# A change to a kernel

A Trainium2 kernel in raw Bass. Each change is traced through the code before it is run; then its result is given, and at the end why.

## The inputs

From the reference program:

~~~python
D_MODEL = 1024
BATCH = 1
SEQ = 256
DEPTH = 2
GRID_W = 64
CTX_LEN = 256
EPS = 1e-6
POOL_WINDOWS = (2, 4, 8, 16)
POOL_GROUPS = 4
POOL_GROUP_DIM = D_MODEL // 16
POOL_WIDTH = POOL_GROUPS * POOL_GROUP_DIM
SGU_CHUNK = 128
SGU_HEADS = 4
SGU_HEAD_DIM = D_MODEL // 16
SGU_WIDTH = SGU_HEADS * SGU_HEAD_DIM
NA_HEAD_DIM = 64
NA_HEADS = D_MODEL // 128
NA_WIDTH = NA_HEADS * NA_HEAD_DIM
NA_KH = 8
NA_KW = 16
ROPE_THETA = 10000.0
N_BRANCH = 3
D_FF = 4 * D_MODEL
P_END = POOL_WIDTH
U_END = P_END + SGU_WIDTH
VS_END = U_END + SGU_WIDTH
Q_END = VS_END + NA_WIDTH
K_END = Q_END + NA_WIDTH
V_END = K_END + NA_WIDTH
PROJ_COLS = V_END + N_BRANCH * D_MODEL
SPLIT_POINTS = (P_END, U_END, VS_END, Q_END, K_END, V_END)
N_MIXERS = 3
D_FF_2 = 4 * D_MODEL
NORM_EPS = 1e-6
ROPE_BASE = 10000.0
A_HEADS = 8
A_DQK = D_MODEL // (2 * A_HEADS)
A_DV = D_MODEL // A_HEADS
A_CHUNK = 128
A_IN = 2 * A_HEADS * A_DQK + A_HEADS * A_DV + D_MODEL + 4 * A_HEADS
SWA_HEADS = 16
def setup_inputs(seed=0):
    out = dict(first_inputs(seed))
    for name, value in second_inputs(seed + 1).items():
        if name != "x":
            out[name + "_2"] = value
    return out
def setup_inputs(seed=0):
    import zlib
    import numpy as np
    out = dict(_drawn_inputs(seed))
    spreads = {}
    factors = {'na_rpb': 7.042,
     'norm_mix_2': 6.592,
     'norm_ffn_2': 4.599,
     'mlstm_head_norm_2': 8.0,
     'swa_sink_2': 8.0,
     'final_norm_2': 2.797}
    for name, (base, spread) in spreads.items():
        noise = np.random.default_rng([zlib.crc32(name.encode()), seed]).standard_normal(out[name].shape)
        drawn = base * np.exp(spread * noise) if base else spread * noise
        out[name] = jnp.asarray(drawn.astype(out[name].dtype))
    for name, factor in factors.items():
        out[name] = (out[name] * factor).astype(out[name].dtype)
    return out
~~~

## The kernel

This version passes the check below. Parts that the changes do not touch are left out, as marked.

~~~python
from contextlib import ExitStack
import numpy as np
import concourse.bass as bass
from concourse import mybir
F32 = mybir.dt.float32
F32R = mybir.dt.float32r
ALU = mybir.AluOpType
ACT = mybir.ActivationFunctionType
AX_X = mybir.AxisListType.X
P = 128
D = 1024
KC = D // P
LAT = 256
CTX = 256
ALL = LAT + CTX
DFF = 4 * D
EPS = 1e-6
NEG = -1e30
GRID = 64
HD = 64
QSCALE = HD ** -0.5
RPB_H, RPB_W = 15, 31
SLOTS = 3
TILE = 2048
MH = 8
MDV = D // MH
V_COND = 0
# ... lines 28 to 30 left out
V_FIN = V_N2 + 4 * KC
# ... lines 32 to 35 left out
A_ROPE, A_MASK = 768, 1280
A_MF = 0
A_SIZE = 2048
# ... lines 39 to 45 stand in the diff
        steps = []
        for i, e in enumerate(tiles):
            st = dict(s=n["s"] if e is not None else None, u=n["u"], units=e or 0, mods=[], modu=None)
            n["s"] += e is not None
            n["u"] += e or 0
            if i >= skip and i % every == 0:
                st["mods"], mods = mods[:per], mods[per:]
                if any(half for _, _, half in st["mods"]):
                    st["modu"] = n["mu"]
                    n["mu"] += 1
            steps.append(st)
        assert not mods
        n["u"] += units
        n["x"] += splits
        ph.update(steps=steps, end=n["u"])
        if kind == "to_h":
# ... lines 62 to 67 stand in the diff
        return [(layer, b, half) for b in range(first, last) for half in range(2)]
    phase("mod0", tiles=(None,) * 4, mods=blocks(0, 0, 4), per=2, layer=0, cols=ALL)
    for layer in range(4):
        block, l = layer // 2, layer % 2
# ... lines 72 to 79 stand in the diff
        if layer == 1:
            phase("load_ctx", block=1)
        if block == 0:
            phase("b1_in", tiles=(nt, 2, nt, 2, 2, 2, 2, 4, 4),
                  mods=blocks(0, 4, 8) if l == 0 else blocks(2, 0, 2), every=1 + l, skip=1, **base)
# ... lines 85 to 115 left out
def build(nc, io):
    plan = make_plan()
    ctx = ExitStack()
    with ctx:
        def sb(name, shape, dtype=F32):
            return ctx.enter_context(nc.sbuf_tensor(name, shape, dtype))
        def sem(name):
            return ctx.enter_context(nc.semaphore(name))
# ... lines 124 to 132 left out
        with nc.sbuf_tensor("af", [P, 16, 512], F32) as af:
# ... lines 134 to 136 left out
        bias = sb("bias", [P, 2, 512])
        with nc.sbuf_tensor("x0_h", [P, 4, 512], F32R) as x0_h, nc.sbuf_tensor("x0_l", [P, 4, 512], F32R) as x0_l:
            pass
        scr = sb("scr", [P, 2, 2, 512])
        pt = sb("pt", [P, 2, 2, 4, P])
# ... lines 142 to 149 stand in the diff
        gain = sb("gain", [P, 2, KC, 2])
        sgub = sb("sgub", [4, 2, P])
        gateb = sb("gateb", [MH, 4])
        sink = sb("sink", [P, 16])
# ... lines 154 to 157 left out
        lnst = sb("lnst", [P, 8])
# ... lines 159 to 161 left out
        PS = ctx.enter_context(nc.psum_tensor("PS", [P, 8, 512], F32))
# ... lines 163 to 178 left out
        G = scr[0:MH, :, :, :].rearrange("p a b n -> p (a b) n")
# ... lines 180 to 183 left out
        msq = af[:, 8:16, :]
# ... lines 185 to 187 left out
        sqb = scr[:, 0, :, :]
        ssum = pt[:, 0, 0, :, :].rearrange("p b n -> p (b n)")
        nrm = scr[:, 1, :, :]
        rs = pt[:, 1, 0, :, :].rearrange("p b n -> p (b n)")
        s_const = sem("const_loaded")
        s_mcsum = sem("mod_block_summed")
        s_mcol = sem("mod_columns_ready")
# ... lines 195 to 197 left out
        s_wh = sem("weights_rounded")
        s_wl = sem("weights_split")
# ... lines 200 to 205 stand in the diff
        s_unit = sem("unit_done")
        s_free = [sem(f"bank_evacuated_{i}") for i in range(4)]
        s_silu = sem("silu_ready")
# ... lines 209 to 215 stand in the diff
        s_pool = sem("pool_step")
        s_ff = sem("hidden_ready")
# ... lines 218 to 225 left out
        s_ptd = sem("probsT_by_dve")
        s_pv = sem("pv_done")
# ... lines 228 to 237 stand in the diff
        s_D = sem("m_decay_args")
        s_A = sem("m_decay_ready")
# ... lines 240 to 243 left out
        s_mt = sem("m_transposed")
        s_mpt = sem("m_probsT_ready")
# ... lines 246 to 252 stand in the diff
        s_hs = sem("m_gated")
        s_out = sem("out_stored")
# ... lines 255 to 259 left out
        def view4(t):
            return t.rearrange("p (k n) -> p k n", k=4)
        def whole(w, c0):
            split_src.append([(lambda t: view8(t), rows(w[:, c0:c0 + 256]))])
        for ph in plan:
# ... lines 265 to 302 left out
            elif ph["name"] == "s_out":
                w = io["swa_w_out_2"][0].rearrange("(g s j d) n -> s d g j n", g=2, s=2, j=4, d=HD)
                for i in range(4):
                    split_src.append([(lambda t, half=half, g=g: view8(t)[HD * half:HD * half + HD, 4 * g:4 * g + 4, :],
                                       w[half, :, g, :, 256 * i:256 * i + 256])
                                      for half in range(2) for g in range(2)])
            else:
# ... lines 310 to 329 stand in the diff
                push_split(0)
        landed, total = [], [0] * SLOTS
        for t, (_, _, parts) in enumerate(stream):
# ... lines 333 to 335 left out
        for ph in plan:
# ... lines 337 to 342 left out
        def raw_slot(eng, t):
            eng.wait_ge(s_slot[t % SLOTS], landed[t])
            return ring[:, t % SLOTS, :]
# ... lines 346 to 350 left out
        def wait_unit(eng, u):
            eng.wait_ge(s_free[u % 4], u // 4 + 1)
# ... lines 353 to 383 left out
        mod_unit_of = {key[:2]: st["modu"] for ph in plan for st in ph["steps"] for key in st["mods"] if key[2]}
        mod_before = {}
        before = None
        for ph in plan:
            for st in ph["steps"]:
# ... lines 389 to 395 stand in the diff
            return 2 if layer % 2 == 0 or b < 4 else 1
        rpb = io["na_rpb"]
        block = ctx.enter_context(nc.Block())
        @block.sync
        def _(sp):
            for dst, src in ((vec[:, :], io["vec"]), (unit[:, :], io["unit"])):
                sp.dma_start(dst, src).then_inc(s_vec, 16)
            sent = [0]
            def send(upto):
# ... lines 405 to 411 stand in the diff
            def load_bias(ph, i):
                hh = ph["heads"][i][1]
                for r in range(4):
                    off = (8 * ph["l"] + hh) * RPB_H * RPB_W + (7 - r) * RPB_W + 15 - (GRID - 1)
                    src = bass.AP(rpb.tensor, rpb.offset + off, [[1, GRID], [RPB_W, 4], [1, GRID]])
                    dst = bias[GRID * (1 - r % 2):GRID * (1 - r % 2) + GRID, hh % 2,
# ... lines 418 to 436 stand in the diff
                    if ph["block"] == 0:
                        l = ph["l"]
                        parts = ((A_SGU, 512, io["sgu_wT"][l]), (A_WP, 256, io["w_pool_bd"][l]),
                                 (A_ROPE, 512, io["rope1"]), (A_MASK, 512, io["na_mask"]))
                        sp.dma_start(win, io["pool_win"].rearrange("p (k g n) -> p k g n", k=2, g=4)).then_inc(s_aux, 16)
# ... lines 442 to 445 left out
                    for off, n, src in parts:
                        sp.dma_start(aux[:, off:off + n], src).then_inc(s_aux, 16)
                elif kind == "attn" and ph["block"] == 0:
                    wait_units(sp, ph["u"])
                    for i in range(8):
                        if i >= 2:
                            sp.wait_ge(s_nm, ph["head"] + i - 1)
# ... lines 453 to 458 left out
                if kind == "mod0":
                    send(split_raw[0] + 1)
            sp.wait_ge(s_fin, 2 * KC)
# ... lines 462 to 468 stand in the diff
            def tile(st):
                pe.wait_ge(s_wl, st["s"] + 1)
                return w_h[:, st["s"] % 2, :], w_l[:, st["s"] % 2, :]
            def bank(u):
# ... lines 473 to 480 left out
            def fm(u, w, c, src, n, ks=range(KC), wait_input=None):
                out = bank(u)[:, 0:n]
                for k in ks:
                    if wait_input is not None:
                        pe.wait_ge(s_xl, wait_input + k + 1)
                    mm = product(out, [view8(x)[:, k, c] for x in w], [x[:, k, 0:n] for x in src],
                                 k == ks[0], k == ks[-1])
                mm.then_inc(s_unit, 1)
            def tokm(u, w, tt, wait_input=None):
                out = bank(u)[:, 0:256]
                for k in range(KC):
                    if wait_input is not None:
                        pe.wait_ge(s_xl, wait_input + k + 1)
                    mm = product(out, [x[:, k, P * tt:P * tt + P] for x in (a_h, a_l)],
                                 [view8(x)[:, k, :] for x in w], k == 0, k == KC - 1)
                mm.then_inc(s_unit, 1)
            def first_tile(st, need, token_major=False, pitch=P):
                w, n_units = tile(st), st["units"]
                outs = [bank(st["u"] + j) for j in range(n_units)]
                for k in range(KC):
                    pe.wait_ge(s_xl, need + k + 1)
                    for j in range(n_units):
                        if token_major:
                            mm = product(outs[j][:, 0:256], [x[:, k, P * j:P * j + P] for x in (a_h, a_l)],
                                         [view8(x)[:, k, :] for x in w], k == 0, k == KC - 1)
                        else:
                            mm = product(outs[j][:, 0:cols], [view8(x)[:, k, pitch * j:pitch * j + P] for x in w],
                                         [x[:, k, 0:cols] for x in (a_h, a_l)], k == 0, k == KC - 1)
# ... lines 509 to 514 stand in the diff
                pe.wait_ge(s_mtile, mod_count[st["mods"][-1]])
                if st["modu"]:
                    pe.wait_ge(s_mcol, st["modu"])
                out = PS[:, 5, 0:8].rearrange("p (c s) -> p c s", s=2)
                for s in range(mod_vectors(st["mods"][-1])):
                    for c in range(4):
                        mm = nc.tensor.matmul(out[:, c, s:s + 1], acc[:, s, P * c:P * c + P], unit[:, 0:1],
                                              start=True, stop=True)
                mm.then_inc(s_mcsum, 1)
            PA, PM = (a_h, a_l), (m_h, m_l)
            for ph in plan:
# ... lines 526 to 538 stand in the diff
                        w, u = tile(st), st["u"]
# ... lines 540 to 545 left out
                elif kind == "rope":
                    wait_units(pe, u)
                    for c in range(ph["chunks"]):
                        src = rope_chunk(ph, c)
                        nc.tensor.matmul(bank(u + c)[:, 0:LAT], rot[:, ph["block"], :], src,
                                         start=True, stop=True).then_inc(s_unit, 1)
# ... lines 552 to 587 left out
                    first_tile(ph["steps"][0], ph["x"] - KC)
# ... lines 589 to 679 left out
                    first_tile(ph["steps"][0], ph["x"] - KC, False, MH)
# ... lines 681 to 698 left out
                elif kind == "m_heads":
# ... lines 700 to 717 left out
                    def turn(b):
# ... lines 719 to 722 left out
                        for k in range(k0, 4):
                            mm = nc.tensor.transpose(PS[:, 4 + b % 2, P * (k - k0):P * (k - k0) + P],
                                                     mbuf(b)[:, 0, P * (k - k0):P * (k - k0) + P], ident[:, :])
                        mm.then_inc(s_mt, 1)
                    def values(b):
# ... lines 728 to 730 left out
                        if qt == 0 and hh >= 2:
                            pe.wait_ge(s_mvar, hh - 1)
                        for k in range(k0, 4):
                            mm = nc.tensor.matmul(PS[:, 6 + hh % 2, P * qt:P * qt + P], mv[:, k, P * hh:P * hh + P],
                                                  pt[:, b % 2, 0, k - k0, :], start=(k == k0), stop=(k == 3))
# ... lines 736 to 742 stand in the diff
                    qk(0)
# ... lines 744 to 757 left out
                    first_tile(ph["steps"][0], ph["x"] - KC)
# ... lines 759 to 767 left out
        def _(act):
            act.wait_ge(s_vec, 32)
            steps = [0]
            def step(ins):
                steps[0] += 1
                ins.then_inc(s_act, 1)
                act.wait_ge(s_act, steps[0])
# ... lines 775 to 780 stand in the diff
                raw = raw_slot(act, split_raw[n])
# ... lines 782 to 784 left out
            def steps_of(ph):
                for i, st in enumerate(ph["steps"]):
                    if st["s"] is not None:
                        round_w(st["s"] + 1)
                    yield i, st, st["u"]
            def round_hidden(ph, g):
# ... lines 791 to 793 left out
                act.wait_ge(s_ff, 32 * ph["layer"] + 4 * (g % 8) + 4)
# ... lines 795 to 798 left out
            for b in range(2):
                c0 = V_COND + b * 2 * KC
                nc.scalar.activation(silu[:, b, :, :].rearrange("p k n -> p (k n)"),
                                     vec[:, c0:c0 + 2 * KC], ACT.Sigmoid).then_inc(s_silu_a, 1)
            for ph in plan:
                kind, u = ph["kind"], ph["u"]
                cols = ph.get("cols")
                if kind == "mod0":
                    round_w(0)
# ... lines 808 to 816 stand in the diff
                    for k in range(KC):
                        act.wait_ge(s_nrm, KC * n0 + k + 1)
                        if ph["final"]:
                            nc.scalar.activation(h[:, k, 0:LAT], nrm[:, k % 2, 0:LAT], ACT.Copy,
                                                 scale=vec[:, V_FIN + KC * b + k:V_FIN + KC * b + k + 1]
                                                 ).then_inc(s_fin, 1)
                            continue
                        for s, c in segs(ph["width"]):
                            ins = nc.scalar.activation(a_h[:, k, c], nrm[:, k % 2, c], ACT.Identity,
                                                       bias=mod[:, ph["layer"] % 2, 24 * which + k, s:s + 1])
                        ins.then_inc(s_xh, 1)
                elif kind == "b1_in":
                    for i, st, u in steps_of(ph):
                        for j in range(st["units"]):
# ... lines 831 to 836 left out
                            elif i in (3, 4):
                                act.wait_ge(s_unit, u + j + 1)
                                nc.scalar.activation(
                                    qT[:, 2 * (i - 3) + j, 0:cols].rearrange("p (q n) -> p q n", n=P)[:, :, ::-1],
                                    PS[:, (u + j) % 4, 0:cols].rearrange("p (q n) -> p q n", n=P), ACT.Copy,
# ... lines 842 to 852 stand in the diff
                            copy_unit(u + c, hid[:, 2 * i + c, 0:cols], slice(0, cols), ACT.Relu)
# ... lines 854 to 936 left out
                elif kind == "m_heads":
                    def decay(b):
                        nk = ALL if b % 4 < 2 else CTX
                        act.wait_ge(s_D, b + 1)
                        nc.scalar.activation(mbuf(b)[:, :, 0:nk], mbuf(b)[:, :, 0:nk], ACT.Exp).then_inc(s_A, 1)
                    def scale(b):
                        x = mbuf(b)[:, 0, 0:ALL if b % 4 < 2 else CTX]
                        act.wait_ge(s_rc, b + 1)
                        nc.scalar.activation(x, x, ACT.Copy, scale=den[:, b % 2, 1, 0:1]).then_inc(s_scaled, 1)
                    def turned(b):
# ... lines 947 to 950 left out
                        nc.scalar.activation(pt[:, b % 2, 0, 0:nk // P, :],
                                             PS[:, 4 + b % 2, 0:nk].rearrange("p (k n) -> p k n", n=P), ACT.Copy
                                             ).then_inc(s_mpt, 1)
                    def head_out(hh):
# ... lines 955 to 962 stand in the diff
                    n = 4 * MH
# ... lines 964 to 986 left out
        def _(dve):
            dve.wait_ge(s_vec, 32)
            steps = [0]
            def step(ins):
                steps[0] += 1
# ... lines 992 to 998 stand in the diff
            def split_w(n):
# ... lines 1000 to 1004 left out
                V.tensor_tensor(w_l[:, n % 2, :], ring[:, split_raw[n] % SLOTS, :], w_h[:, n % 2, :].bitcast(F32),
                                ALU.subtract).then_inc(s_wl, 1)
            def mod_tile(key, st):
                layer, b, half = key
                w = view4(raw_slot(dve, mod_raw[key]))
                if half == 0 and key in mod_before:
                    dve.wait_ge(s_mcsum, mod_before[key] + 1)
                if half:
                    dve.wait_ge(s_mtile, mod_count[key] - 1)
                nv = mod_vectors(key)
                last = [None, None]
                for k in range(4):
                    for v in range(nv):
                        if last[v] is not None:
                            dve.wait_ge(s_dve, last[v])
                        sc = silu[:, layer // 2, 4 * half + k, v:v + 1]
                        if half == 0 and k == 0:
                            ins = V.tensor_scalar(acc[:, v, :], w[:, k, :], sc, None, ALU.mult)
                        else:
                            ins = V.scalar_tensor_tensor(out=acc[:, v, :], in0=w[:, k, :], scalar=sc,
                                                         in1=acc[:, v, :], op0=ALU.mult, op1=ALU.add)
                        if k == 3 and v == nv - 1:
                            ins.then_inc(s_mtile, 1)
                        else:
                            steps[0] += 1
                            last[v] = steps[0]
                            ins.then_inc(s_dve, 1)
            def mod_columns(st):
                if st["modu"] is None:
                    return
                layer, b, _ = st["mods"][-1]
# ... lines 1036 to 1044 stand in the diff
                    vg = (V_N1, V_N2)[which]
                    step(ins)
                    out = gain[:, which, :, 0:nv]
                    step(V.tensor_scalar(out, m[:, 24 * which + 8:24 * which + 16, 0:nv], 1.0, None, ALU.add))
                    ins = V.tensor_tensor(out, out, vec[:, vg + KC * layer:vg + KC * layer + KC]
                                          .unsqueeze(2).broadcast_to([P, KC, nv]), ALU.mult)
                ins.then_inc(s_mcol, 1)
            def steps_of(ph):
                for i, st in enumerate(ph["steps"]):
                    for key in st["mods"]:
                        mod_tile(key, st)
                    if st["s"] is not None:
                        split_w(st["s"] + 1)
                    yield i, st, st["u"]
                    mod_columns(st)
            def rest_x(n, lo, x, hi):
                dve.wait_ge(s_xh, n + 1)
                V.tensor_tensor(lo, x, hi.bitcast(F32), ALU.subtract).then_inc(s_xl, 1)
            for b in range(2):
# ... lines 1064 to 1082 stand in the diff
                                dve.wait_ge(s_xl, ph["x"] + k - 1)
                            if ph["final"]:
                                V.tensor_tensor(nrm[:, k % 2, 0:w], h[:, k, 0:w], rs[:, 0:w], ALU.mult
                                                ).then_inc(s_nrm, 1)
                                return
                            for s, c in segs(w):
                                ins = V.scalar_tensor_tensor(out=nrm[:, k % 2, c], in0=h[:, k, c],
# ... lines 1090 to 1094 left out
                    for k in range(KC):
                        if ph["final"]:
                            dve.wait_ge(s_fin, KC * ph["block"] + k + 1)
                        else:
                            dve.wait_ge(s_xh, ph["x"] + k + 1)
                            for s, c in segs(w):
                                ins = V.scalar_tensor_tensor(
# ... lines 1102 to 1104 left out
                            ins.then_inc(s_xl, 1)
                        scaled(k + 2)
                elif kind == "b1_in":
                    for i, st, u in steps_of(ph):
# ... lines 1109 to 1111 left out
                        if i == 4:
                            for tt in range(cols // P):
                                wait_unit(dve, ph["steps"][2]["u"] + tt)
                                x = vs_tm[:, tt, :]
                                step(V.reduce_sum(lnst[:, 0:1], x, AX_X))
                                step(V.tensor_scalar(lnst[:, 1:2], lnst[:, 0:1], 1.0 / 256, None, ALU.mult))
# ... lines 1118 to 1129 stand in the diff
                    dve.wait_ge(s_aux, AUX_LANDED[ph["layer"]])
                    wait_units(dve, u)
# ... lines 1132 to 1228 left out
                elif kind == "merge":
                    def rest_y(c):
                        rest_x(ph["x"] + c, m_l[:, c, 0:cols], yT[:, c, 0:cols], m_h[:, c, 0:cols])
                    for i, st, u in steps_of(ph):
                        g = i % 4 - 1
                        for c in range(2 if g >= 0 else 0):
# ... lines 1235 to 1237 left out
                            if g == 0:
                                ins = V.tensor_tensor(y, x, gt, ALU.mult)
                            else:
                                step(V.tensor_tensor(x, x, gt, ALU.mult))
                                ins = V.tensor_tensor(y, y, x, ALU.add)
# ... lines 1243 to 1250 left out
                elif kind == "to_h":
                    dve.wait_ge(s_mcol, mod_unit_of[ph["layer"], 2 * ph["gate"] + 1] + 1)
                    for i, st, u in steps_of(ph):
                        for j in range(st["units"]):
                            c = (2 * i + j) if ph["src"] != "ff" else 4 * (i // 8) + j
                            dve.wait_ge(s_unit, u + j + 1)
                            for s, cc in segs(cols):
                                ins = V.scalar_tensor_tensor(
                                    out=h[:, c, cc], in0=PS[:, (u + j) % 4, cc],
# ... lines 1260 to 1265 stand in the diff
                elif kind == "m_in":
                    def scan_rows(d):
# ... lines 1268 to 1271 left out
                        if d == 0:
                            parts = (slice(LAT, ALL), slice(0, LAT))
                            last = (slice(ALL - 1, ALL), None)
                        else:
                            parts = (slice(ALL - 1, LAT - 1, -1), slice(LAT - 1, None, -1))
                            last = (slice(LAT, LAT + 1), None)
# ... lines 1278 to 1287 left out
                        ins = V.tensor_tensor(B, B, M, ALU.add)
# ... lines 1289 to 1314 left out
                elif kind == "m_heads":
# ... lines 1316 to 1318 left out
                    def args(b, d):
                        hh, qt = b // 4, b % 4
                        c0 = 0 if qt < 2 else LAT
# ... lines 1322 to 1326 left out
                        ins = V.scalar_tensor_tensor(out=mbuf(b)[:, d, 0:nk], in0=PS[:, d, c0:ALL],
                                                     scalar=tm[:, 0, qt, hh, d:d + 1],
# ... lines 1329 to 1342 stand in the diff
                    n = 4 * MH
                    for b in range(2):
                        args(b, 0)
                        args(b, 1)
                    for b in range(n):
# ... lines 1348 to 1362 left out
                        V.reciprocal(rc, rc).then_inc(s_rc, 1)
                        if b + 2 < n:
                            args(b + 2, 1)
# ... lines 1366 to 1373 stand in the diff
                            k = b // 4 - 2
                            rest_x(ph["x"] + k, a_l[:, k, :], hs[:, k, :], a_h[:, k, :])
# ... lines 1376 to 1382 stand in the diff
                elif kind == "s_in":
                    for i, st, u in steps_of(ph):
# ... lines 1385 to 1389 left out
        @block.gpsimd
        def _(pool):
            pool.wait_ge(s_const, CONST)
# ... lines 1393 to 1407 stand in the diff
                    nc.gpsimd.tensor_tensor(ssum[:, c], x, x, ALU.mult).then_inc(s_pool, 1)
                    return
                steps[0] += 1
# ... lines 1411 to 1421 stand in the diff
                pool.wait_ge(s_xh, x0 + g + 1)
                if g:
                    pool.wait_ge(*hidden_free(ph, g))
                hi, lo = (x[:, :, 0:cols] for x in hidden_pair(g))
                nc.gpsimd.tensor_tensor(lo, hid[:, 4 * (g % 8):4 * (g % 8) + 4, 0:cols],
                                        hi.bitcast(F32), ALU.subtract).then_inc(s_xl, 1)
            def gated(hh):
                pool.wait_ge(s_hn, hh + 1)
                nc.gpsimd.tensor_tensor(hs[:, hh, :], hs[:, hh, :], sigo[:, hh, :], ALU.mult).then_inc(s_hs, 1)
            for ph in plan:
# ... lines 1432 to 1438 left out
                elif kind == "ff1":
                    for i in range(32):
                        wait_unit(pool, ph["steps"][i // 2]["u"] + i % 2)
                        x = hid[:, i, 0:cols]
                        nc.gpsimd.tensor_tensor(x, x, x, ALU.mult).then_inc(s_ff, 1)
                        if i == 27:
                            rest_hidden(ph, 0)
                elif kind == "to_h" and ph["src"] == "ff":
                    for g in range(1, 16):
                        rest_hidden(ph, g)
                        if ph["layer"] == 1 and g < 9:
# ... lines 1450 to 1456 stand in the diff
                elif kind == "attn":
                    def mask_bias(i):
# ... lines 1459 to 1461 left out
                        nc.gpsimd.tensor_tensor(b, b, aux[:, A_MASK:A_MASK + 512], ALU.add).then_inc(s_bias, 1)
                    if ph["block"] == 0:
                        pool.wait_ge(s_aux, AUX_LANDED[ph["layer"]])
                        for i in range(8):
                            mask_bias(i)
                elif kind == "m_heads":
                    for hh in range(MH):
                        pool.wait_ge(s_mo, hh + 1)
                        nc.gpsimd.tensor_tensor(msq[:, hh, :], hs[:, hh, :], hs[:, hh, :], ALU.mult).then_inc(s_msq, 1)
                        if hh:
                            gated(hh - 1)
                    gated(MH - 1)
# ... lines 1474 to 1481 stand in the diff
        for j in range(HD // 2):
            lo, hi = base + 2 * j, base + 2 * j + 1
            rot[hi, 0, lo] = -1.0
# ... lines 1485 to 1546 left out
    io, sent = {}, {}
# ... lines 1548 to 1550 left out
        io[name] = nc.dram_tensor(f"in_{name}", x.shape, F32, kind="ExternalInput").ap()
# ... lines 1552 to 1555 left out
~~~

## The check

Each version is built for the chip and then run in the instruction-level simulator with its race detector on. The run must end, and the outputs must be finite and agree with the reference within bounds. A version can fail by a data race, a semaphore race, a deadlock, NaN or inf, wrong values, a read of memory that it has not written, or a refusal by the build. The simulator fills memory that was never written with NaN and refuses most reads of bytes that still belong to an earlier tile.

## Change 1, to the kernel above

~~~diff
--- before.py
+++ after.py
@@ -39,7 +39,7 @@
 def make_plan():
     phases = []
     hunits = []
-    n = dict(s=0, u=0, x=0, norm=0, head=0, mu=0, final=0, y=0)
+    n = dict(s=0, u=0, x=0, norm=0, sq=0, sq7=0, head=0, mu=0, final=0, y=0)
     def phase(kind, tiles=(), units=0, mods=(), per=1, every=1, skip=0, splits=0, **kw):
         ph = dict(kind=kind, norm=n["norm"], head=n["head"], x=n["x"], y=n["y"], u=n["u"], mu=n["mu"], **kw)
         mods = list(mods)
@@ -62,6 +62,10 @@
             hunits[:] = [st["u"] + c for st in steps for c in range(st["units"])]
         if kind == "norm":
             ph["hunits"] = list(hunits)
+            ph["squares"] = {0: "first", 5: "switch"}.get(n["norm"], "layer")
+            ph["sq"], ph["sq7"] = n["sq"], n["sq7"]
+            n["sq"] += ph["squares"] != "switch"
+            n["sq7"] += ph["squares"] == "layer"
         phases.append(ph)
         return ph
     def blocks(layer, first, last):
@@ -72,8 +76,6 @@
         cols = ALL if l == 0 else LAT
         nt = cols // P
         base = dict(layer=layer, block=block, l=l, cols=cols)
-        if layer == 0:
-            phase("load_ctx", block=0)
         phase("aux", **base)
         phase("norm", final=False, which=0, width=ALL, splits=KC, **base)
         n["norm"] += 1
@@ -142,8 +144,9 @@
         aux = sb("aux", [P, A_SIZE])
         rot = sb("rot", [P, 2, P])
         ident = sb("ident", [P, P])
-        ones = sb("ones", [P, P])
-        unit = sb("unit", [P, 2])
+        unit = sb("unit", [P, 4])
+        mean_d = unit[:, 1:2].broadcast_to([P, P])
+        mean_head = unit[:, 2:3].broadcast_to([P, P])
         vec = sb("vec", [P, V_END])
         silu = sb("silu", [P, 2, KC, 2])
         mod = sb("mod", [P, 2, 48, 2])
@@ -200,6 +203,7 @@
         s_xh = sem("input_rounded")
         s_xl = sem("input_split")
         s_mtile = sem("mod_tile_used")
+        s_mtpe = sem("mod_tile_multiplied")
         s_fin = sem("final_norm_written")
         s_ctxld = sem("context_loaded")
         s_aux = sem("tables_loaded")
@@ -209,7 +213,11 @@
         s_silu_a = sem("silu_sigmoid")
         s_sq = sem("square_sum_ready")
         s_sqm = sem("mean_square_done")
-        s_std = sem("std_ready")
+        s_rstd = sem("inverse_deviation_ready")
+        s_sq7 = sem("last_square_ready")
+        s_sqctx = sem("context_square_sum_ready")
+        s_sqlat = sem("latent_squares_ready")
+        s_sqp = sem("latent_squares_summed")
         s_nrm = sem("normed_ready")
         s_dve = sem("dve_step")
         s_act = sem("act_step")
@@ -228,10 +236,10 @@
         s_o = sem("attn_out_ready")
         s_y = sem("gated_branch_added")
         s_sgu = sem("sgu_normed")
-        s_lnv = sem("ln_var")
-        s_lns = sem("ln_std")
         s_ga = sem("gate_exp")
         s_gd = sem("gate_rows_ready")
+        s_lnv = sem("sgu_variance_ready")
+        s_lns = sem("sgu_inverse_deviation_ready")
         s_gr = sem("guard_ready")
         s_rows = sem("m_decay_rows_ready")
         s_qk = sem("m_qk_done")
@@ -246,7 +254,6 @@
         s_mpv = sem("m_pv_done")
         s_mo = sem("m_out_ready")
         s_msq = sem("m_squares")
-        s_mrs = sem("m_var_sqrt")
         s_mms = sem("m_mean_square")
         s_mvar = sem("m_variance")
         s_hn = sem("m_normed")
@@ -310,20 +317,29 @@
                 for i in range(4):
                     whole(io["w_o"][l] if ph["name"] == "w_o" else io["mlstm_w_out_2"][0], 256 * i)
         stream, split_raw, mod_raw = [], {}, {}
-        def push_mods(st):
-            for key in st["mods"]:
+        by_pe = [(0, b, half) for b in (0, 2) for half in range(2)]
+        def push_mods(mods):
+            for key in mods:
                 layer, b, half = key
                 w = io["w_mod" if layer < 2 else "ada_w_2"][layer % 2]
                 mod_raw[key] = len(stream)
-                stream.append(("mod", len(mod_raw),
+                if key not in by_pe:
+                    what, count = "mod", 1 + sum(x[0] == "mod" for x in stream)
+                elif half:
+                    what, count = "mod_pe_end", b + 1
+                else:
+                    what, count = "mod_pe", b // 2 + 1
+                stream.append((what, count,
                                [(lambda t: view4(t), rows(w[512 * half:512 * half + 512, 512 * b:512 * b + 512]))]))
         def push_split(s):
             if s < len(split_src):
                 split_raw[s] = len(stream)
                 stream.append(("split", s + 1, split_src[s]))
+        push_mods([(0, b + up, half) for b in (0, 2) for half in range(2) for up in (1, 0)])
         for ph in plan:
             for st in ph["steps"]:
-                push_mods(st)
+                if ph["kind"] != "mod0":
+                    push_mods(st["mods"])
                 if st["s"] is not None:
                     push_split(st["s"] + 1)
             if ph["kind"] == "mod0":
@@ -389,7 +405,7 @@
                 for key in st["mods"]:
                     if key[2] == 0 and before is not None:
                         mod_before[key] = before
-                if st["modu"] is not None:
+                if st["modu"] is not None and st["mods"][-1] not in by_pe:
                     before = st["modu"]
         def mod_vectors(key):
             layer, b, _ = key
@@ -405,7 +421,7 @@
                 for t in range(sent[0], upto):
                     if t >= SLOTS:
                         what, count, _ = stream[t - SLOTS]
-                        sp.wait_ge(s_wl if what == "split" else s_mtile, count)
+                        sp.wait_ge(dict(split=s_wl, mod=s_mtile, mod_pe=s_mtpe, mod_pe_end=s_mcsum)[what], count)
                     for put, src in stream[t][2]:
                         sp.dma_start(put(ring[:, t % SLOTS, :]), src).then_inc(s_slot[t % SLOTS], 16)
                 sent[0] = max(sent[0], upto)
@@ -418,19 +434,19 @@
                                LAT * (r // 2):LAT * (r // 2) + LAT]
                     sp.dma_start(dst.rearrange("p (i c) -> p i c", i=4), src).then_inc(s_biasld[i % 2], 16)
             send(SLOTS)
-            for dst, src in ((ones[:, :], io["ones"]),
-                             (ident[:, :], io["ident"]), (rot[:, :, :], io["rot"]),
+            for dst, src in ((ident[:, :], io["ident"]), (rot[:, :, :], io["rot"]),
                              (sgub[:, :, :], io["sgub"]), (gateb[:, :], io["gateb"]),
                              (sink[:, :], io["swa_sink_2"].partition_broadcast(P)),
                              (h[:, :, 0:LAT], io["xT"].rearrange("(k p) n -> p k n", p=P))):
                 sp.dma_start(dst, src).then_inc(s_const, 16)
+            def load_ctx(b):
+                sp.dma_start(h[:, :, LAT:ALL], io[f"ctxT{b}"].rearrange("(k p) n -> p k n", p=P)).then_inc(s_ctxld, 16)
+            load_ctx(0)
             for ph in plan:
                 kind = ph["kind"]
                 if kind == "load_ctx":
-                    if ph["block"] == 1:
-                        sp.wait_ge(s_xl, ph["x"])
-                    sp.dma_start(h[:, :, LAT:ALL], io[f"ctxT{ph['block']}"].rearrange("(k p) n -> p k n", p=P)
-                                 ).then_inc(s_ctxld, 16)
+                    sp.wait_ge(s_xl, ph["x"])
+                    load_ctx(1)
                 elif kind == "aux":
                     if ph["layer"] > 0:
                         wait_units(sp, ph["u"])
@@ -462,7 +478,7 @@
             sp.dma_start(io["out"].rearrange("(k p) n -> p k n", p=P), h[:, :, 0:LAT]).then_inc(s_out, 16)
             sp.wait_ge(s_out, 16)
         AUX_LANDED = [80, 160, 176, 208]
-        CONST = 112
+        CONST = 96
         @block.tensor
         def _(pe):
             pe.wait_ge(s_vec, 32)
@@ -509,6 +525,18 @@
                         if k == KC - 1:
                             mm.then_inc(s_unit, 1)
                 mod_unit(st)
+            def mod_block(st):
+                if st["modu"]:
+                    pe.wait_ge(s_mcol, st["modu"] - 1)
+                out = PS[:, 6, 0:8].rearrange("p (c s) -> p c s", s=2)
+                for key in st["mods"]:
+                    w, half = view4(raw_slot(pe, mod_raw[key])), key[2]
+                    for c in range(4):
+                        for k in range(4):
+                            mm = nc.tensor.matmul(out[:, c, :], w[:, k, P * c:P * c + P], silu[:, 0, 4 * half + k, :],
+                                                  start=(half == 0 and k == 0), stop=(half == 1 and k == 3),
+                                                  skip_group_check=True)
+                    mm.then_inc(s_mcsum if half else s_mtpe, 1)
             def mod_unit(st):
                 if st["modu"] is None:
                     return
@@ -526,13 +554,32 @@
                 kind, u = ph["kind"], ph["u"]
                 cols = ph.get("cols")
                 if kind == "mod0":
+                    pe.wait_ge(s_silu, 2)
                     for st in ph["steps"]:
-                        mod_unit(st)
+                        if st["mods"][-1] in by_pe:
+                            mod_block(st)
+                        else:
+                            mod_unit(st)
                     pe.wait_ge(s_const, CONST)
                 elif kind == "norm":
-                    pe.wait_ge(s_sq, ph["norm"] + 1)
-                    nc.tensor.matmul(PS[:, 4, 0:ph["width"]], ones[:, :], ssum[:, 0:ph["width"]],
-                                     start=True, stop=True).then_inc(s_sqm, 1)
+                    w = ph["width"]
+                    if ph["squares"] == "first":
+                        pe.wait_ge(s_sq, ph["sq"] + 1)
+                        nc.tensor.matmul(PS[:, 4, 0:w], mean_d, ssum[:, 0:w], start=True, stop=True).then_inc(s_sqm, 1)
+                    elif ph["squares"] == "layer":
+                        pe.wait_ge(s_sq, ph["sq"] + 1)
+                        nc.tensor.matmul(PS[:, 4, 0:w], mean_d, ssum[:, 0:w], start=True, stop=False)
+                        pe.wait_ge(s_sq7, ph["sq7"] + 1)
+                        nc.tensor.matmul(PS[:, 4, 0:w], mean_d, nrm[:, 0, 0:w], start=False, stop=True
+                                         ).then_inc(s_sqm, 1)
+                    else:
+                        pe.wait_ge(s_sqctx, 1)
+                        pe.wait_ge(s_sqlat, 1)
+                        nc.tensor.matmul(PS[:, 4, LAT:ALL], mean_d, ssum[:, LAT:ALL], start=True, stop=True)
+                        for k in range(KC):
+                            pe.wait_ge(s_sqlat, k + 1)
+                            nc.tensor.matmul(PS[:, 4, 0:LAT], mean_d, sqb[:, k % 2, 0:LAT], start=(k == 0),
+                                             stop=(k == KC - 1)).then_inc(s_sqp if k < KC - 1 else s_sqm, 1)
                 elif kind == "b1_in":
                     first_tile(ph["steps"][0], ph["x"] - KC, token_major=True)
                     for i, st in enumerate(ph["steps"][1:], 1):
@@ -736,7 +783,7 @@
                         mm.then_inc(s_mpv, 1)
                     def mean_square(hh):
                         pe.wait_ge(s_msq, hh + 1)
-                        nc.tensor.matmul(PS[:, 6 + hh % 2, :], ones[:, :], msq[:, hh, :], start=True, stop=True
+                        nc.tensor.matmul(PS[:, 6 + hh % 2, :], mean_head, msq[:, hh, :], start=True, stop=True
                                          ).then_inc(s_mms, 1)
                     n = 4 * MH
                     decay_rows(0)
@@ -775,6 +822,9 @@
             def copy_unit(u, out, src_cols, func=ACT.Copy, m=P, **kw):
                 act.wait_ge(s_unit, u + 1)
                 nc.scalar.activation(out, PS[0:m, u % 4, src_cols], func, **kw).then_inc(s_free[u % 4], 1)
+            def inverse_root(out, x):
+                step(nc.scalar.activation(out, x, ACT.Ln, bias=unit[:, 3:4]))
+                return nc.scalar.activation(out, out, ACT.Exp, scale=-0.5)
             def round_w(n):
                 if n >= NSPLIT:
                     return
@@ -808,9 +858,9 @@
                     act.wait_ge(s_const, CONST)
                 elif kind == "norm":
                     n0 = ph["norm"]
+                    w = ph["width"]
                     act.wait_ge(s_sqm, n0 + 1)
-                    nc.scalar.activation(rs[:, 0:ph["width"]], PS[:, 4, 0:ph["width"]], ACT.Sqrt,
-                                         bias=unit[:, 1:2]).then_inc(s_std, 1)
+                    inverse_root(rs[:, 0:w], PS[:, 4, 0:w]).then_inc(s_rstd, 1)
                     which, b = ph["which"], ph["block"]
                     if not ph["final"]:
                         act.wait_ge(s_mcol, mod_unit_of[ph["layer"], 6 * which + 3] + 1)
@@ -842,11 +892,9 @@
                                     scale=QSCALE).then_inc(s_free[(u + j) % 4], 1)
                             elif i >= 7:
                                 copy_unit(u + j, v_tm[:, j, 256 * (i - 7):256 * (i - 7) + 256], slice(0, 256))
-                        if i == 4:
-                            ln0 = 4 * ph["l"]
-                            for tt in range(cols // P):
-                                act.wait_ge(s_lnv, ln0 + tt + 1)
-                                nc.scalar.activation(lnst[:, 4:5], lnst[:, 3:4], ACT.Sqrt).then_inc(s_lns, 1)
+                        for tt in range(cols // P if i == 4 else 0):
+                            act.wait_ge(s_lnv, 4 * ph["l"] + tt + 1)
+                            inverse_root(lnst[:, 4:5], lnst[:, 3:4]).then_inc(s_lns, 1)
                 elif kind == "ff1":
                     for i, st, u in steps_of(ph):
                         for c in range(2):
@@ -955,8 +1003,8 @@
                         act.wait_ge(s_mpv, 4 * hh + 4)
                         nc.scalar.activation(hs[:, hh, :], PS[:, 6 + hh % 2, :], ACT.Copy).then_inc(s_mo, 1)
                     def deviation(hh):
-                        act.wait_ge(s_mvar, hh + 1)
-                        nc.scalar.activation(msq[:, hh, :], msq[:, hh, :], ACT.Sqrt).then_inc(s_mrs, 1)
+                        act.wait_ge(s_mms, hh + 1)
+                        inverse_root(msq[:, hh, :], PS[:, 6 + hh % 2, :]).then_inc(s_mvar, 1)
                     def round_out(hh):
                         act.wait_ge(s_hs, hh + 1)
                         nc.scalar.activation(a_h[:, hh, :], hs[:, hh, :], ACT.Copy).then_inc(s_xh, 1)
@@ -992,7 +1040,6 @@
                 ins.then_inc(s_dve, 1)
                 dve.wait_ge(s_dve, steps[0])
             V = nc.vector
-            lnc = [0]
             def copy_unit(u, out, src_cols):
                 dve.wait_ge(s_unit, u + 1)
                 V.tensor_copy(out, PS[:, u % 4, src_cols]).then_inc(s_free[u % 4], 1)
@@ -1036,9 +1083,10 @@
                 nv, mu = mod_vectors(st["mods"][-1]), st["modu"]
                 dve.wait_ge(s_mcsum, mu + 1)
                 m = mod[:, layer % 2, :, :]
+                bank = 6 if st["mods"][-1] in by_pe else 5
                 b0 = V_BMOD + 48 * layer + 4 * b
                 ins = V.tensor_tensor(m[:, 4 * b:4 * b + 4, 0:nv],
-                                      PS[:, 5, 0:8].rearrange("p (c s) -> p c s", s=2)[:, :, 0:nv],
+                                      PS[:, bank, 0:8].rearrange("p (c s) -> p c s", s=2)[:, :, 0:nv],
                                       vec[:, b0:b0 + 4].unsqueeze(2).broadcast_to([P, 4, nv]), ALU.add)
                 if b in (3, 9):
                     which = 0 if b == 3 else 1
@@ -1064,19 +1112,24 @@
                 c0 = V_COND + b * 2 * KC
                 dve.wait_ge(s_silu_a, b + 1)
                 x = silu[:, b, :, :].rearrange("p k n -> p (k n)")
-                step(V.tensor_tensor(x, x, vec[:, c0:c0 + 2 * KC], ALU.mult))
+                V.tensor_tensor(x, x, vec[:, c0:c0 + 2 * KC], ALU.mult).then_inc(s_silu, 1)
+            dve.wait_ge(s_silu, 2)
             for ph in plan:
                 kind, u = ph["kind"], ph["u"]
                 cols = ph.get("cols")
                 if kind == "mod0":
-                    for _ in steps_of(ph):
-                        pass
+                    for st in ph["steps"]:
+                        if st["mods"][-1] in by_pe:
+                            continue
+                        for key in st["mods"]:
+                            mod_tile(key, st)
+                        mod_columns(ph["steps"][st["modu"] - 1])
+                        mod_columns(st)
                     split_w(0)
                     dve.wait_ge(s_const, CONST)
                 elif kind == "norm":
                     n0, w = ph["norm"], ph["width"]
-                    dve.wait_ge(s_std, n0 + 1)
-                    step(V.reciprocal(rs[:, 0:w], rs[:, 0:w]))
+                    dve.wait_ge(s_rstd, n0 + 1)
                     def scaled(k):
                         if k < KC:
                             if k >= 2 and not ph["final"]:
@@ -1118,12 +1171,10 @@
                                 step(V.tensor_scalar(x, x, lnst[:, 1:2], None, ALU.subtract))
                                 step(V.tensor_tensor_reduce(pt[:, 0, 0, 0:2, :].rearrange("p b n -> p (b n)"), x, x,
                                                             1.0, 0.0, ALU.mult, ALU.add, lnst[:, 2:3]))
-                                V.tensor_scalar(lnst[:, 3:4], lnst[:, 2:3], 1.0 / 256, EPS, ALU.mult, ALU.add
+                                V.tensor_scalar(lnst[:, 3:4], lnst[:, 2:3], 1.0 / 256, None, ALU.mult
                                                 ).then_inc(s_lnv, 1)
-                                lnc[0] += 1
-                                dve.wait_ge(s_lns, lnc[0])
-                                step(V.reciprocal(lnst[:, 5:6], lnst[:, 4:5]))
-                                ins = V.tensor_scalar(x, x, lnst[:, 5:6], None, ALU.mult)
+                                dve.wait_ge(s_lns, 4 * ph["l"] + tt + 1)
+                                ins = V.tensor_scalar(x, x, lnst[:, 4:5], None, ALU.mult)
                                 if tt == cols // P - 1:
                                     ins.then_inc(s_sgu, 1)
                 elif kind == "rope":
@@ -1260,6 +1311,10 @@
                                     scalar=mod[:, ph["layer"] % 2, 8 * ph["gate"] + c, s:s + 1],
                                     in1=h[:, c, cc], op0=ALU.mult, op1=ALU.add)
                             ins.then_inc(s_free[(u + j) % 4], 1)
+                            if c == KC - 1:
+                                wait_unit(dve, u + j)
+                                V.tensor_tensor(nrm[:, 0, 0:cols], h[:, c, 0:cols], h[:, c, 0:cols], ALU.mult
+                                                ).then_inc(s_sq7, 1)
                 elif kind == "ff1":
                     for _ in steps_of(ph):
                         pass
@@ -1329,14 +1384,9 @@
                                                      in1=mask[:, d, qt % 2, 0:nk], op0=ALU.add, op1=ALU.min)
                         if d == 1:
                             ins.then_inc(s_D, 1)
-                    def variance(hh):
-                        dve.wait_ge(s_mms, hh + 1)
-                        V.tensor_scalar(msq[:, hh, :], PS[:, 6 + hh % 2, :], D / MDV, EPS, ALU.mult, ALU.add
-                                        ).then_inc(s_mvar, 1)
                     def normed(hh):
                         r = msq[:, hh, :]
-                        dve.wait_ge(s_mrs, hh + 1)
-                        step(V.reciprocal(r, r))
+                        dve.wait_ge(s_mvar, hh + 1)
                         V.scalar_tensor_tensor(out=hs[:, hh, :], in0=hs[:, hh, :],
                                                scalar=vec[:, V_HN + hh:V_HN + hh + 1], in1=r,
                                                op0=ALU.mult, op1=ALU.mult).then_inc(s_hn, 1)
@@ -1366,8 +1416,6 @@
                         dve.wait_ge(s_scaled, b + 1)
                         V.scalar_tensor_tensor(out=x0, in0=x1, scalar=rc[:, 1:2], in1=x0, op0=ALU.mult, op1=ALU.add
                                                ).then_inc(s_P, 1)
-                        if b > 4 and b % 4 == 3:
-                            variance(b // 4 - 1)
                         if b > 4 and b % 4 == 1 and b > 8:
                             normed(b // 4 - 2)
                         if b > 8 and b % 4 == 3:
@@ -1376,7 +1424,6 @@
                     normed(MH - 2)
                     k = MH - 2
                     rest_x(ph["x"] + k, a_l[:, k, :], hs[:, k, :], a_h[:, k, :])
-                    variance(MH - 1)
                     normed(MH - 1)
                     k = MH - 1
                     rest_x(ph["x"] + k, a_l[:, k, :], hs[:, k, :], a_h[:, k, :])
@@ -1393,15 +1440,21 @@
             steps = [0]
             squared = []
             def square(ph, k):
-                if ph["which"] == 0 and ph["l"] == 0:
-                    if ph["block"] == 1:
-                        pool.wait_ge(s_fin, k + 1)
-                    elif k == 0:
+                if ph["squares"] == "switch":
+                    pool.wait_ge(s_fin, k + 1)
+                    if k >= 2:
+                        pool.wait_ge(s_sqp, k - 1)
+                    x = h[:, k, 0:LAT]
+                    nc.gpsimd.tensor_tensor(sqb[:, k % 2, 0:LAT], x, x, ALU.mult).then_inc(s_sqlat, 1)
+                    return
+                if ph["squares"] == "first":
+                    if k == 0:
                         pool.wait_ge(s_ctxld, 16)
-                else:
+                    add_square(k, slice(0, ALL), s_sq if k == KC - 1 else None)
+                elif k < KC - 1:
                     wait_unit(pool, ph["hunits"][k])
-                add_square(k, slice(0, LAT if ph["layer"] == 2 and ph["which"] == 0 else ph["width"]), k == KC - 1)
-            def add_square(k, c, last):
+                    add_square(k, slice(0, ph["width"]), s_sq if k == KC - 2 else None)
+            def add_square(k, c, last=None):
                 x = h[:, k, c]
                 if k == 0:
                     steps[0] += 1
@@ -1411,11 +1464,11 @@
                 nc.gpsimd.tensor_tensor(sqb[:, k % 2, c], x, x, ALU.mult).then_inc(s_pool, 1)
                 pool.wait_ge(s_pool, steps[0])
                 ins = nc.gpsimd.tensor_tensor(ssum[:, c], ssum[:, c], sqb[:, k % 2, c], ALU.add)
-                if not last:
+                if last is None:
                     steps[0] += 1
                     ins.then_inc(s_pool, 1)
                 else:
-                    ins.then_inc(s_sq, 1)
+                    ins.then_inc(last, 1)
             def rest_hidden(ph, g):
                 x0 = ph["x"]
                 cols = ph["cols"]
@@ -1450,7 +1503,7 @@
                             if g == 1:
                                 pool.wait_ge(s_ctxld, 32)
                                 pool.wait_ge(*release[ph["steps"][0]["s"]])
-                            add_square(g - 1, slice(LAT, ALL), False)
+                            add_square(g - 1, slice(LAT, ALL), s_sqctx if g == KC else None)
                         if 10 <= g < 14:
                             square(plan[plan.index(ph) + 1 if ph["layer"] % 2 else plan.index(ph) + 2], g - 10)
                             squared.append(g - 10)
@@ -1474,8 +1527,7 @@
 _SHAPES = None
 def shape_constants():
     c = {}
-    c["ones"] = np.full((P, P), 1.0 / D, np.float32)
-    c["unit"] = np.stack([np.ones(P), np.full(P, EPS)], axis=1).astype(np.float32)
+    c["unit"] = np.tile(np.array([1.0, 1.0 / D, 1.0 / MDV, EPS], np.float32), (P, 1))
     c["ident"] = np.eye(P, dtype=np.float32)
     rot = np.zeros((P, 2, P), np.float32)
     for base in (0, HD):
~~~

### Trace

1. Hunks in order.
- Plan: counters `sq`, `sq7`; each norm labelled first, switch or layer; `load_ctx` of block 0 dropped.
- `ones` removed; `unit` becomes [P,4]; `mean_d`, `mean_head` are step-0 broadcasts. New semaphores.
- Stream: eight layer-0 mod tiles reordered; `by_pe` keys released on `s_mtpe`/`s_mcsum`; `mod_before` skips them.
- SP: six constant loads, `load_ctx(0)` early, `CONST = 96`.
- PE: `mod_block` into PS bank 6; three norm forms on bank 4; `mean_head` on banks 6, 7.
- ACT: `inverse_root` (Ln, Exp) for `rs`, `lnst[:,4:5]`, `msq`.
- DVE: bank 6 or 5 in `mod_columns`; `s_silu`; new mod0 loop; last square into `nrm[:,0]`; `variance` removed.
- Pool: `square` split three ways; `s_sqctx`, `s_sqlat`.

2. Constants. The loads are ident, rot, sgub, gateb, sink and h: 6×16 = 96, which matches. `unit` = [1, 1/D, 1/MDV, EPS] arrives on `s_vec`, and PE and ACT wait for 32. The old variance was sum/D × D/MDV + EPS; the new one is sum/MDV with bias `unit[:,3:4]`, the same value. exp(−0.5·ln v) = v^−0.5. `step` orders Ln before Exp. The broadcasts are the stationary operand, with dim 0 over partitions and a later step of 0. The Trainium skill does not say whether a zero step is refused there, so this stays open as a build risk.

3. mod0 steps. `blocks(0,0,4)` with `per=2` gives step b = [(0,b,0),(0,b,1)], modu = b. Steps 0 and 2 are `by_pe`. Stream order for b=0, with slot t%3:
- t0 (0,1,0), mod count 1, slot 0
- t1 (0,0,0), mod_pe 1, slot 1
- t2 (0,1,1), mod 2, slot 2
- t3 (0,0,1), mod_pe_end 1, slot 0

For b=2:
- t4 (0,3,0), mod 3, slot 1
- t5 (0,2,0), mod_pe 2, slot 2
- t6 (0,3,1), mod 4, slot 0
- t7 (0,2,1), mod_pe_end 3, slot 1

4. Ring waits. t3 needs `s_mtile`≥1, t4 `s_mtpe`≥1, t5 `s_mtile`≥2, t6 `s_mcsum`≥1, t7 `s_mtile`≥3, t8 `s_mtile`.. corrected: t8 releases t5, so `s_mtpe`≥2; t9 `s_mtile`≥4; t10 `s_mcsum`≥3. PE increments `s_mcsum` in order: block 0 →1, unit 1 →2, block 2 →3, unit 3 →4, so the counts 1 and 3 fit. `mod_count` is formed in lines left out.

5. Deadlock? PE's `mod_block(0)` consumes t1 and t3; t3 needs only DVE's first tile. DVE runs t0, t2, then `mod_columns(step0)` (`s_mcsum`≥1, `s_mcol`→1). PE's `mod_unit(1)` waits for `s_mtile` and `s_mcol`≥1, giving 2. `mod_columns(step1)` takes `s_mcol`→2. `mod_block(2)` waits `s_mcol`≥1, so DVE's bank 6 read is finished; it needs t7, which needs DVE's (0,3,0). That tile has `mod_before` = 1 and waits `s_mcsum`≥2, already met, which guards `acc`. (0,3,1) needs t6 and `s_mcsum`≥1. The chain has no cycle. `mod_unit(3)` waits `s_mcol`≥3, which covers the bank 5 read of step 1.

6. Accumulation in `mod_block`. The flag is `start=(half == 0 and k == 0)` inside `for c in range(4)`. So for half 0 it is set four times, for c = 0, 1, 2, 3, all into bank 6, columns 2c and 2c+1, on 128 partitions. Does a later start disturb the earlier groups? The Trainium skill, "PSUM — Partial Sum Buffer", states that a first matmul clears the written-bits of the whole 2 KiB bank on the quadrants it writes, and that a matmul without the flag overwrites where the bit is clear.
- Half 0, c=0: k=0 clears the bank and writes columns 0–1; k=1..3 add.
- c=1, k=0 clears the bank again, so the bits of columns 0–1 are gone while the data stay.
- c=2 and c=3 do the same. After half 0, only columns 6–7 hold set bits.
- Half 1, c=0, k=0 has no start and finds columns 0–1 clear: it overwrites the half-0 partial sum, then k=1..3 add. The same happens for c=1 and c=2. Only c=3 adds.

Chunks 0–2 of mod blocks 0 and 2 therefore carry only contraction rows 512–1023. `skip_group_check=True` is passed by name to waive the group check, and the simulator follows the written-bits. `mod_unit` differs: each of its matmuls is start and stop in one. `mod_columns` copies these values into `mod[:,0,0:4]` and `mod[:,0,8:12]`. Those are the shift bias `24*which + k` and the gain slice `8:16` of the first norm. The values are finite, half of each dot product is missing, and this holds on every schedule.

7. `s_silu`. DVE increments it twice; PE and DVE each wait for 2. The old `step` was on `s_dve`, whose `steps` counter simply starts lower. Whether left-out lines also use `s_silu` cannot be seen.

8. Norm counters. Norm 0 is first: Pool waits `s_ctxld`≥16 at k=0, increments `s_sq` at k=7, and PE waits for 1. For layer norms, Pool sums k=0..6 and signals at k=6, while DVE writes the square of chunk 7 into `nrm[:,0]`. Each to_h phase increments `s_sq7` once. Norm 5 is preceded by a final norm (layer) and not by a to_h, so one increment pairs with each layer norm, provided `sq7` advances as printed.

9. Reuse of `nrm[:,0]`.
- The DVE square follows `wait_unit(dve, u+j)`, its own h write.
- Earlier ACT reads of `nrm` finished before DVE's `s_xh` waits in the previous norm.
- PE's read precedes `s_sqm`, then `s_rstd`, which DVE awaits before `scaled(0)`.
- `nrm` is `scr[:,1]` and `sqb` is `scr[:,0]`, so Pool's writes are disjoint.
- The square covers `0:cols` while PE reads `0:w`; the widths of later norms are set in lines left out.

10. Switch norm. Pool writes `sqb[k%2]` after `s_fin`≥k+1, and for k≥2 after `s_sqp`≥k−1, which is PE's read of k−2. `s_sqp` reaches 7 and the largest wait is 6. In bank 4, the context matmul is complete (start and stop) before k=0 clears the bits; its data stay and only columns 0:256 accumulate afterwards. The wait on `s_sqlat`≥1 implies `s_fin`≥1, so ACT's earlier bank 4 read is over. `s_sqctx` fires at g=8, after `add_square(7)`. This group is sound.

11. Heads and SGU. `deviation` now waits `s_mms`≥hh+1, which orders its write of `msq` after PE's read. It increments `s_mvar`, which PE's `values` awaits (hh−1) before reusing the bank, and `normed` awaits too. The position of `deviation` in ACT's loop is in lines left out. For SGU, layer 0 gives counts 1..4 and layer 1 gives 5..6 on both engines. ACT's next write of `lnst[:,4:5]` waits `s_lnv`, incremented by a later DVE instruction than the read, on completion, after several `step` waits.

12. Weighing. The semaphore counts close wherever they are printed. A build refusal of the zero-step stationary operand is possible and would come first, but no printed rule supports it. The repeated `start` in `mod_block` is certain on every schedule and drops half of the layer-0 shift and scale sums for six of eight chunks. The run is expected to end with finite outputs outside the bounds.

Verdict before the run: it gives wrong values (chance of passing: 7 in 100).

### Result

The version failed with a data race.

~~~text
RaceCondition: Single-core race (core 0)
READ(gain) without proper synchronization with prior op WRITE(gain) which is DVE instruction #40, but this READ is only synchronized with DVE instructions through #39.
Prior Instruction I-16779 : DVE TensorTensor wait:S[dve_step]>=30 out=[dt.float32@gain_set:[[32, 128], [1, 16]]] in=[dt.float32@gain_set:[[32, 128], [1, 16]], dt.float32@vec_set+224:[[316, 128], [1, 8], [0, 2]]] op=AluOpType.mult  update:S[mod_columns_ready]++1
Current Instruction I-16784 : DVE TensorScalarPtr wait:S[inverse_deviation_ready]>=1 out=[dt.float32@scr_set+1024:[[2048, 128], [1, 256]]] in=[dt.float32@h_set:[[4096, 128], [1, 256]], dt.float32@gain_set:[[32, 128], [1, 1]], dt.float32@pt_set+1024:[[2048, 128], [1, 256]]] op0=AluOpType.mult reverse0=False op1=AluOpType.mult reverse1=False apply_transpose=False is_tensor_scalar_addr=False is_scalar_tensor_tensor=True is_tensor_tensor_scan=False negate_second_output=False 
~~~

## Trying a fix

The message says that DVE's first norm multiply reads `gain` while DVE has only observed its own instructions through #39. Instruction #40 is the `ALU.mult` in `mod_columns`, which writes `gain` and increments only `s_mcol`. The change set this off by deleting `step(V.reciprocal(rs[:, 0:w], rs[:, 0:w]))`, whose `s_dve` wait had covered #40; `s_rstd` carries no such order. DVE needs the `s_mcol` count that ACT already awaits, at the reader, which covers every non-final norm. Separately, step 6 holds: in `mod_block` each `start` clears the written-bits of all bank 6, so half 1 overwrites chunks 0 to 2 instead of adding. Each chunk's eight matmuls have to run as one closed group, which also needs no `skip_group_check`.

~~~diff
--- before.py
+++ after.py
@@ -530,12 +530,12 @@
                     pe.wait_ge(s_mcol, st["modu"] - 1)
                 out = PS[:, 6, 0:8].rearrange("p (c s) -> p c s", s=2)
-                for key in st["mods"]:
-                    w, half = view4(raw_slot(pe, mod_raw[key])), key[2]
-                    for c in range(4):
+                ws = [view4(raw_slot(pe, mod_raw[key])) for key in st["mods"]]
+                for c in range(4):
+                    for half, w in enumerate(ws):
                         for k in range(4):
                             mm = nc.tensor.matmul(out[:, c, :], w[:, k, P * c:P * c + P], silu[:, 0, 4 * half + k, :],
-                                                  start=(half == 0 and k == 0), stop=(half == 1 and k == 3),
-                                                  skip_group_check=True)
-                    mm.then_inc(s_mcsum if half else s_mtpe, 1)
+                                                  start=(half == 0 and k == 0), stop=(half == 1 and k == 3))
+                        if c == 3:
+                            mm.then_inc(s_mcsum if half else s_mtpe, 1)
             def mod_unit(st):
                 if st["modu"] is None:
@@ -1131,4 +1131,6 @@
                     n0, w = ph["norm"], ph["width"]
                     dve.wait_ge(s_rstd, n0 + 1)
+                    if not ph["final"]:
+                        dve.wait_ge(s_mcol, mod_unit_of[ph["layer"], 6 * ph["which"] + 3] + 1)
                     def scaled(k):
                         if k < KC:
~~~

DVE increments `s_mcol` itself before each norm, so the new wait cannot deadlock and orders the `gain` write before its read. In `mod_block` a later `start` now meets only finished chunks. Both tiles must be resident: t3 needs only t0 freed, and t7 only t4, while t4 needs `s_mtpe` from block 0, so no cycle forms. Counts stay as they were. Another ordering lost with the removed `step` calls, behind left-out lines, is the main risk. Chance of passing: 77 in 100.

The patched version passed the check.

The pass confirms that the `gain` read is now ordered, with no second race behind it; the patched version was not run on a chip. The wait is a cure: it asks for the increment that the write itself carries. The `mod_block` hunk was tested only together with it, so no run showed the wrong values or that hunk's effect alone. It gives up an overlap: PE now needs both tiles before its first product and frees the first tile only in chunk 3. The sentence that t7 needs only t4 freed is too short: SP sends in order, so t7 also comes after the waits for t5 (`s_mtile`≥2) and t6 (`s_mcsum`≥1), and as neither needs block 2, no cycle forms.

## Why change 1 failed

The deciding rule comes from the message: a DVE read must be ordered by a wait or an explicit drain after the DVE write, and queue order does not count. Before the change, the wait of the deleted `step` on `s_dve`, for a later DVE instruction, gave that order.

The wait on `s_rstd` brings nothing in its place. PE's last `s_mcol` wait, in `mod_unit` of step 3, is for 3, and ACT waits for 4 only after `inverse_root`.

The message is stricter than the Trainium skill, "VectorE: DVE Perf Modes". That page measured stale scalars between consecutive DVE ops and found that one intervening DVE op removes them. `split_w(0)` intervenes here, so likely only the checker objects; not run on a chip.

The trace in hindsight. No step visited the removal of `step(V.reciprocal(rs[:, 0:w], rs[:, 0:w]))` from DVE's norm. Step 1 omits it from the DVE line. Step 9 notes `s_rstd`, "which DVE awaits before `scaled(0)`", but tests only `nrm`, as if the new wait replaced everything that the old lines ordered.

The only printed DVE wait on `s_mcol` was in `to_h`. Step 5 followed `s_mcol` to 3 and never asked who waits for 4. The operand line naming `gain` is left out, but an unwaited write just before the norm was visible.

Steps 2 to 5 hold in their printed counts. Step 6's repeated `start` in bank 6 is a fault by the PSUM page's rule, and the patched version does not have it; the race stopped the failing version before its values could be compared. The build risk of steps 2 and 12 did not come about, and step 12's expectation that the run would end was false.

To carry over. When a change deletes an instruction wrapped in `step(...)`, its wait on the engine's own semaphore goes too: list the earlier writes of that engine, including those that signal only other engines, and find which wait still orders each before its next read on the same engine.
